# A change to a kernel

A Trainium2 kernel in Tile. Each change is traced through the code before it is run; then its result is given, and at the end why.

## The inputs

From the reference program:

~~~python
D_MODEL = 1024
BATCH = 1
SEQ = 512
DEPTH = 1
ATTN_HEADS = 8
ATTN_HEAD_DIM = 64
ATTN_QK = ATTN_HEADS * 2 * ATTN_HEAD_DIM
ATTN_V = ATTN_HEADS * 2 * ATTN_HEAD_DIM
Q_BLOCK = 128
REL_BUCKETS = 32
REL_MAX_DIST = 128
SSM_EXPAND = 2
SSM_INNER = SSM_EXPAND * D_MODEL
SSM_HEAD_DIM = 64
SSM_HEADS = SSM_INNER // SSM_HEAD_DIM
SSM_GROUPS = 8
SSM_HEADS_PER_GROUP = SSM_HEADS // SSM_GROUPS
SSM_STATE = 128
SSM_CONV = 4
SSM_CHUNK = 128
SSM_CONV_DIM = SSM_INNER + 2 * SSM_GROUPS * SSM_STATE
FFN_DIM = ((8 * D_MODEL // 3 + 127) // 128) * 128
FFN_CONV = 3
N_BRANCHES = 2
IN_PROJ_SIZES = (ATTN_QK, ATTN_QK, ATTN_V, SSM_INNER, SSM_CONV_DIM, 2 * SSM_HEADS, N_BRANCHES * D_MODEL)
IN_PROJ_DIM = 2 * ATTN_QK + ATTN_V + SSM_INNER + SSM_CONV_DIM + 2 * SSM_HEADS + N_BRANCHES * D_MODEL
RMS_EPS = 1e-6
kernel_name = "hybrid_diffattn_bissd_convglu"
~~~

The reference program's inputs, by name, type and shape:

~~~text
x: float32 [1, 512, 1024]
norm1_w: float32 [1, 1024]
w_in: float32 [1, 1024, 11328]
q_norm_w: float32 [1, 64]
k_norm_w: float32 [1, 64]
rel_bias: float32 [32, 8]
lambda_q1: float32 [1, 64]
lambda_k1: float32 [1, 64]
lambda_q2: float32 [1, 64]
lambda_k2: float32 [1, 64]
subln_w: float32 [1, 128]
w_attn_out: float32 [1, 1024, 1024]
ssm_conv_w: float32 [1, 4, 4096]
ssm_conv_b: float32 [1, 4096]
dt_bias_f: float32 [1, 32]
a_log_f: float32 [1, 32]
dt_bias_b: float32 [1, 32]
a_log_b: float32 [1, 32]
d_skip: float32 [1, 32]
ssm_norm_w: float32 [1, 2048]
w_ssm_out: float32 [1, 2048, 1024]
w_out: float32 [1, 1024, 1024]
norm2_w: float32 [1, 1024]
w_ffn_up: float32 [1, 1024, 5632]
ffn_conv_w: float32 [1, 3, 5632]
ffn_conv_b: float32 [1, 5632]
w_ffn_down: float32 [1, 2816, 1024]
~~~

## The kernel

This version passes the check below. Parts that the changes do not touch are left out, as marked.

~~~python
from contextlib import ExitStack
import concourse.bass as bass
import concourse.tile as tile
from concourse import mybir
from concourse.masks import make_identity
from concourse._compat import with_exitstack
F32 = mybir.dt.float32
F32R = mybir.dt.float32r
I32 = mybir.dt.int32
AF = mybir.ActivationFunctionType
ALU = mybir.AluOpType
AX = mybir.AxisListType
ADD, SUB, MUL, MAX, MIN = ALU.add, ALU.subtract, ALU.mult, ALU.max, ALU.min
P = 128
T = 512
D = 1024
NT = T // P
KD = D // P
HEADS = 8
GROUPS = 8
GH = 4
# ... lines 22 to 25 left out
CW = 256
HW = 512
C_Q, C_K, C_V, C_Z, C_X, C_B, C_C, C_DT, C_GA, C_GS = (
# ... lines 29 to 39 left out
def hybrid_block_kernel(ctx: ExitStack, tc, x, w_in, w_attn, w_ssm, w_out, w_up, w_down,
# ... lines 41 to 48 left out
    dram = ctx.enter_context(tc.tile_pool(name="dram", bufs=1, space=bass.MemoryType.DRAM))
    hstack = ExitStack()
    hpool = hstack.enter_context(pool("hbig"))
    V, A, G, PE, SY = nc.vector, nc.scalar, nc.gpsimd, nc.tensor, nc.sync
    uid = [0]
    def nm(s):
        uid[0] += 1
        return f"{s}_{uid[0]}"
# ... lines 57 to 59 left out
    def open_banks(name, **banks):
        phase["stack"] = ExitStack()
        phase["pool"] = phase["stack"].enter_context(
            tc.tile_pool(name=name, bufs=1, space=PS, reuse_waits="tile"))
        phase["banks"] = banks
    def bank(tag):
        if tag not in phase["banks"]:
            tag = "t"
        return phase["pool"].tile([P, 512], F32, tag=tag, bufs=phase["banks"][tag], name=nm(tag))
# ... lines 69 to 88 left out
        for _ in range(3):
# ... lines 90 to 98 left out
        raw = wtile("raw", (nk, sum(s.shape[-1] for s in srcs)), F32, 3)
# ... lines 100 to 105 left out
    class RowChunk:
        def __init__(self, srcs, nk=KD, cw=CW, share=(), between=None):
            hk = 4 * CW // cw
            self.hk, self.parts = hk, []
            for k0 in range(0, nk, hk):
                n = min(hk, nk - k0)
                raw = load_raw(srcs, k0, n)
                if between and not k0:
                    between()
                hi, lo = wtile("whi", (n, cw), F32R, 3), wtile("wlo", (n, cw), F32R, 3)
                A.copy(hi, raw)
                (G if k0 in share else V).tensor_tensor(lo, raw, f(hi), SUB)
                self.parts.append((hi, lo))
        def h(self, kt):
            return self.parts[kt // self.hk][0][:, kt % self.hk, :]
        def l(self, kt):
            return self.parts[kt // self.hk][1][:, kt % self.hk, :]
    class ColChunk:
        def __init__(self, srcs, nk=KD):
            raws = [(k0, min(4, nk - k0), load_raw(srcs, k0, min(4, nk - k0))) for k0 in range(0, nk, 4)]
            self.parts = []
            for j in range(2):
                hi, lo = wtile("whi", (nk, P), F32R, 3), wtile("wlo", (nk, P), F32R, 3)
                for k0, n, raw in raws:
                    src = raw[:, :, j * P:(j + 1) * P]
                    A.copy(hi[:, k0:k0 + n, :], src)
                    V.tensor_tensor(lo[:, k0:k0 + n, :], src, f(hi[:, k0:k0 + n, :]), SUB)
                self.parts.append((hi, lo))
        def h(self, j, kt):
            return self.parts[j][0][:, kt, :]
        def l(self, j, kt):
            return self.parts[j][1][:, kt, :]
    def wview(w):
        return w.rearrange("(kt p) c -> p kt c", p=P)
    w_in_v, w_attn_v, w_ssm_v, w_out_v, w_up_v, w_down_v = map(
        wview, (w_in, w_attn, w_ssm, w_out, w_up, w_down))
    def wcols(v, c0, n=CW):
        return v[:, :, c0:c0 + n]
    class Split:
        def __init__(self, his, los, per):
            self.per, self.hi, self.lo = per, his, los
        def h(self, kt, t0=0, n=T):
            return self.hi[kt // self.per][:, kt % self.per, t0:t0 + n]
        def l(self, kt, t0=0, n=T):
            return self.lo[kt // self.per][:, kt % self.per, t0:t0 + n]
    def mm3(ps, lhi, llo, rhi, rlo, first, last):
        PE.matmul(ps, lhsT=lhi, rhs=rhi, start=first, stop=False)
        PE.matmul(ps, lhsT=lhi, rhs=rlo, start=False, stop=False)
        PE.matmul(ps, lhsT=llo, rhs=rhi, start=False, stop=last)
    def feat(w, j, act, nk=KD, k0=0):
        return last_of(feat_steps(w, j, act, nk, k0))
    def feat_steps(w, j, act, nk=KD, k0=0):
        ps = bank("mm")
        for kt in range(nk):
            mm3(ps, w.h(j, kt), w.l(j, kt), act.h(k0 + kt), act.l(k0 + kt), kt == 0, kt == nk - 1)
            yield 0.64
        return ps
    def feat2(w, j, act, nk=KD):
        ps = bank("mm")
# ... lines 165 to 169 left out
    def token(w, act, tb, nk=KD):
        return last_of(token_steps(w, act, tb, nk))
    def token_steps(w, act, tb, nk=KD):
        ps = bank("mm")[:, :CW]
        for kt in range(nk):
# ... lines 175 to 177 left out
    def mk_h():
        return hpool.tile([P, 4, T], F32R, tag="h", bufs=4, name=nm("h"))
    def mk_yo():
        return yopool.tile([P, 2, T], F32R, tag="yo", bufs=8, name=nm("yo"))
    def mk_yb(tag="yb"):
        return yopool.tile([P, 2, T], F32, tag=tag, bufs={"yb": 4, "yo": 8}[tag], name=nm("yb"))
    def norm_transpose(xw, xsrc, rstd, nrow, dst, tb):
        for q in range(2):
# ... lines 186 to 191 left out
            for b in range(4 // per):
                kt = 4 * q + b * per
                src = ps[:, b * per * P:(b + 1) * per * P].rearrange("p (k t) -> p k t", t=P)
                hi = dst.hi[kt // per][:, kt % per:kt % per + per, tb * P:(tb + 1) * P]
                lo = dst.lo[kt // per][:, kt % per:kt % per + per, tb * P:(tb + 1) * P]
# ... lines 197 to 199 left out
    def run(gen):
        for _ in gen:
            pass
# ... lines 203 to 208 left out
    def weave(main, fill, ratio):
        owed = 0.0
        for _ in main:
            owed += ratio
            while owed >= 1.0:
                owed -= 1.0
                next(fill, None)
        run(fill)
    def chain(*gens):
        for g in gens:
            yield from g
# ... lines 220 to 224 left out
    hT = Split([mk_h(), mk_h()], [mk_h(), mk_h()], 4)
    xt = [wide() for _ in range(NT)]
# ... lines 227 to 230 left out
    for _ in range(2):
        ps = bank("mm")
# ... lines 233 to 238 left out
        PE.matmul(n1row[q], lhsT=one1, rhs=n1r[:, q * 512:(q + 1) * 512], start=True, stop=True)
    def norm1(tb):
        sq = wide("yo")
# ... lines 242 to 253 left out
    rows = cpool.tile([P, 4 * 64 + 32], F32, name="rows")
    nlam = cpool.tile([P, 1], F32, name="nlam")
    acsD = dram.tile([GROUPS, NT, 2, GH, P], F32, name="acsD")
    mixD = dram.tile([KD, P, T], F32, name="mixD")
    dtk = cpool.tile([P, NT, 64], F32, name="dtk")
    acs = cpool.tile([P, NT, 64], F32, name="acs")
    eacs = cpool.tile([P, NT, 64], F32, name="eacs")
    elast = cpool.tile([P, NT, 64], F32, name="elast")
    wst = cpool.tile([P, NT, 64], F32, name="wst")
    hd = cpool.tile([64, 2], F32, name="hd")
    na = cpool.tile([64, 1], F32, name="na")
    def table(sp):
# ... lines 266 to 275 left out
        SY.dma_start(tabD, tb_sb)
    def parameters(sp):
        SY.dma_start(pp, pp_d)
        SY.dma_start(rows, rows_d.to_broadcast([P, 4 * 64 + 32]))
        SY.dma_start(hd, hd_d)
        pr = sp.tile([P, 2, 64], F32, name="pr")
        lv = rows[:, 0:256].rearrange("p (a b d) -> p a b d", a=2, b=2)
        G.tensor_tensor(pr, lv[:, :, 0, :], lv[:, :, 1, :], MUL)
        ls = sp.tile([P, 2], F32, name="ls")
        V.tensor_reduce(ls, pr, AX.X, ADD)
        A.activation(ls, ls, AF.Exp)
        V.tensor_tensor(nlam, ls[:, 1:2], ls[:, 0:1], SUB)
        V.tensor_scalar(nlam, nlam, -LAMBDA_INIT, None, ADD)
        G.tensor_scalar(pp[:, O_CW:O_SN], pp[:, O_CW:O_SN], 0.5, None, MUL)
        for w in range(3):
            c = O_FW + w * 2 * NF
            G.tensor_scalar(pp[:, c:c + NF], pp[:, c:c + NF], 0.5, None, MUL)
        G.tensor_scalar(pp[:, O_FB:O_FB + NF], pp[:, O_FB:O_FB + NF], 0.5, None, MUL)
        G.tensor_scalar(pp[:, O_QN:O_QN + 1], pp[:, O_QN:O_QN + 1], -0.125, None, MUL)
        G.tensor_scalar(pp[:, O_SUB:O_SUB + 1], pp[:, O_SUB:O_SUB + 1], 1.0 - LAMBDA_INIT, None, MUL)
    def gate_of(dst, ps):
        A.activation(dst, ps, AF.Tanh, scale=0.5)
    o_hi, o_lo = [], []
    gate_a = [None] * 4
    def dt_part(ap):
        wdt = ColChunk([wcols(w_in_v, C_DT, CW)])
        ps = yield from feat_steps(wdt, 0, hT)
        big = [wide("yo") for _ in range(3)]
# ... lines 304 to 307 left out
        A.activation(u, u, AF.Exp, scale=-1.0)
# ... lines 309 to 312 left out
        A.activation(t2, t, AF.Square)
        A.activation(p_, t2, AF.Copy, scale=1.0 / 13.0)
# ... lines 315 to 317 left out
        V.tensor_scalar(xx, xx, 0.0, None, MAX)
        V.scalar_tensor_tensor(p_, p_, 2.0, xx, MUL, ADD)
        A.activation(na, hd[:, 1:2], AF.Exp)
# ... lines 321 to 323 left out
        G.memset(one, 1.0)
        G.memset(one[:, 0:T:P], 0.0)
        V.tensor_tensor_scan(acf[0:32], one[0:32], da[0:32], 0.0, MUL, ADD)
        V.tensor_tensor_scan(acf[32:64, ::-1], one[32:64], da[32:64, ::-1], 0.0, MUL, ADD)
        for d in range(2):
            for g in range(GROUPS):
                r0 = d * 32 + g * GH
                SY.dma_start(acsD[g, :, d].rearrange("c h l -> h c l"),
                             acf[r0:r0 + GH].rearrange("h (c l) -> h c l", l=P))
        yield None
        for src, dst in ((dtf, dtk), (acf, acs)):
            ps = bank("tq")
            for c in range(NT):
                PE.transpose(ps[:, c * 64:(c + 1) * 64], src[:, c * P:(c + 1) * P], ident[:64, :64])
            V.tensor_copy(dst.rearrange("p c h -> p (c h)"), ps[:, :256])
        A.activation(eacs, acs, AF.Exp)
        sel = halves[5][:, :2 * P].rearrange("p (d l) -> p d l", d=2)
        G.memset(sel, 1.0)
        for d, row in ((0, P - 1), (1, 0)):
            G.affine_select(out=sel[:, d, :], in_=sel[:, d, :], pattern=[[0, P]], compare_op=ALU.is_equal,
                            fill=0.0, base=-row, channel_multiplier=1)
        yield None
        ps = bank("tq")
        psv = ps[:, :256].rearrange("p (c h) -> p c h", h=64)
        for d in range(2):
            for c in range(NT):
                PE.matmul(psv[:, c, d * 32:(d + 1) * 32], lhsT=sel[:, d, :], rhs=acs[:, c, d * 32:(d + 1) * 32],
                          start=True, stop=True)
        A.activation(elast, psv, AF.Exp)
# ... lines 353 to 359 stand in the diff
            ssq = ap.tile([P, 2, 16], F32, tag="ssq", bufs=2, name=nm("ssq"))
            qk = []
            for i, c0 in enumerate((C_Q, C_K)):
                if i or w is None:
                    w = RowChunk([wcols(w_in_v, c0 + hp * CW)])
                qt = ap.tile([P, NT, CW], F32, tag="qk", bufs=4, name=nm("qk"))
                qk.append(qt)
                for tb in range(NT):
                    ps = yield from token_steps(w, hT, tb)
                    A.copy(qt[:, tb, :], ps)
                    sq = ap.tile([P, CW], F32, tag="sq", bufs=2, name=nm("sq"))
                    A.activation(sq, ps, AF.Square)
                    V.tensor_reduce(ssq[:, i, tb * 4:(tb + 1) * 4],
                                    sq.rearrange("p (m d) -> p m d", d=64), AX.X, ADD)
                    yield 0.0
                r = rstd_of(ssq[:, i, :], 16, 64)
                v3 = qt.rearrange("p t (m d) -> p (t m) d", d=64)
                V.tensor_tensor(v3, v3, r.unsqueeze(2).broadcast_to([P, 16, 64]), MUL)
            w = RowChunk([wcols(w_in_v, C_V + hp * CW)])
            vt = ap.tile([P, NT, CW], F32, tag="v", bufs=2, name=nm("v"))
            pairs[hp] = (qk, vt)
            for tb in range(NT):
                ps = yield from token_steps(w, hT, tb)
                A.copy(vt[:, tb, :], ps)
                yield 0.0
            v_done.add(hp)
        def head_prep(h, i, parts):
            qk, _ = pairs[h // 2]
            ps = bank("tq")
            hh = h % 2
            for tb in range(NT):
                PE.transpose(ps[:, tb * P:(tb + 1) * P], qk[i][:, tb, hh * P:(hh + 1) * P], ident)
            hi = ap.tile([P, T], F32R, tag="qkh", bufs=4, name=nm("qkh"))
            lo = ap.tile([P, T], F32R, tag="qkl", bufs=4, name=nm("qkl"))
            hv_, lv_ = (hi[:, ::-1], lo[:, ::-1]) if i == 0 else (hi, lo)
            w = col((O_QN, O_KN)[i])
            A.activation(hv_, ps, AF.Copy, scale=w)
            V.scalar_tensor_tensor(lv_, ps, w, f(hv_), MUL, SUB)
            parts.append((hi, lo))
        def head_start(h):
            bias = ap.tile([P, 896], F32, tag="bias", bufs=2, name=nm("bias"))
            SY.dma_start(bias, bass.AP(tensor=tabD.tensor, offset=tabD.offset + h * 1024, ap=[[1, P], [1, 896]]))
            osb = ap.tile([P, NT, P], F32, tag="osb", bufs=2, name=nm("osb"))
            oss = ap.tile([P, NT], F32, tag="oss", bufs=2, name=nm("oss"))
            return bias, [], osb, oss
        probs, attT = {}, {}
        def logits(h, qb0, state):
            (qh, ql), (kh, kl) = state[1]
            lgs = [[bank("lg") for _ in range(2)] for _ in range(2)]
            for qb in (qb0, qb0 + 1):
                qs = slice(qb * P, (qb + 1) * P)
                for i, (a, b) in enumerate(((qh, kh), (qh, kl), (ql, kh))):
                    for m in range(2):
                        mp = slice(m * 64, m * 64 + 64)
                        PE.matmul(lgs[qb - qb0][m], lhsT=a[mp, qs], rhs=b[mp, :], start=(i == 0), stop=(i == 2))
            for qb in (qb0, qb0 + 1):
                softmaxes(h, qb, state, lgs[qb - qb0])
        def softmaxes(h, qb, state, lgs):
            bias = state[0]
            mn, sm, rs = (ap.tile([P, 2], F32, tag=t, bufs=6, name=nm(t)) for t in ("mn", "smx", "rs"))
            pe = []
            for m in range(2):
                ps = lgs[m]
                lg = ap.tile([P, T], F32, tag="lg", bufs=10, name=nm("lg"))
                V.tensor_tensor_reduce(lg, ps, bias[:, qb * P:qb * P + T], 1.0, 3.0e38, ADD, MIN, mn[:, m:m + 1])
                pe.append(lg)
            for m in range(2):
                A.activation(pe[m], pe[m], AF.Exp, scale=-1.0, bias=mn[:, m:m + 1], accum_out=sm[:, m:m + 1])
            V.reciprocal(rs, sm)
            V.tensor_tensor(rs[:, 1:2], rs[:, 1:2], nlam, MUL)
            A.activation(pe[1], pe[1], AF.Copy, scale=rs[:, 1:2])
            V.scalar_tensor_tensor(pe[0], pe[0], rs[:, 0:1], pe[1], MUL, ADD)
            probs[h, qb] = pe[0]
        def prob_transpose(h, qb):
            ps = bank("ta")
            for kb in range(NT):
                PE.transpose(ps[:, kb * P:(kb + 1) * P], probs[h, qb][:, kb * P:(kb + 1) * P], ident)
            attT[h, qb] = at = ap.tile([P, T], F32, tag="at", bufs=2, name=nm("at"))
            A.copy(at, ps)
        def times_v(h, qb, state):
            _, _, osb, oss = state
# ... lines 441 to 446 left out
            sq = ap.tile([P, P], F32, tag="osq", bufs=2, name=nm("osq"))
            A.activation(sq, po, AF.Square, accum_out=oss[:, qb:qb + 1])
        def head_end(h, state):
            _, _, osb, oss = state
# ... lines 451 to 459 left out
            hi, lo = o_hi[-1][:, hh, ::-1], o_lo[-1][:, hh, ::-1]
            A.activation(hi, ps, AF.Copy, scale=col(O_SUB))
            V.scalar_tensor_tensor(lo, ps, col(O_SUB), f(hi), MUL, SUB)
        def attend(fill):
            STAGES = {"av": 0.86, "tr": 0.43, "qk": 1.95, "end": 0.43, "prep": 0.43}
            NEVER, SLOT, HOLD = 1.0e9, 1.5, 2.5
            states, done, normed, clock = {}, {}, {0: 6.0}, 0.0
            used = [-9.0, -9.0]
            nxt = dict.fromkeys(STAGES, 0)
            def after(stage, i, lag):
                return 0.0 if i < 0 else done[stage, i] + lag if (stage, i) in done else NEVER
            def when(stage):
                i = nxt[stage]
                if stage == "prep":
                    h = i // 2
                    if h == HEADS:
                        return NEVER
                    return max(normed.get(h // 2, NEVER), after("qk", 2 * h - 2, 0.0), after("end", h - 2, 0.0),
                               after("prep", i - 1, SLOT), after("end", nxt["end"] - 1, SLOT))
                if stage == "end":
                    if i == HEADS:
                        return NEVER
                    return max(after("av", NT * i + NT - 1, 7.5), after("prep", nxt["prep"] - 1, SLOT))
                if stage == "qk":
                    if i == HEADS * NT // 2:
                        return NEVER
                    return max(after("prep", i // 2 * 2 + 1, 2.2), after("qk", i - 1, 6.0),
                               after("tr", 2 * i - NT + 1, 0.0))
                if i == HEADS * NT:
                    return NEVER
                if stage == "tr":
                    return max(after("qk", i // 2, (11.0, 14.0)[i % 2]), after("tr", i - 1, 2.0))
                if i // (2 * NT) not in v_done:
                    return NEVER
                return max(after("tr", i, 4.2), after("av", i - 1, 1.2))
            def emit(stage):
                i = nxt[stage]
                h, qb = divmod(2 * i if stage == "qk" else i, NT)
                if stage == "prep":
                    if i % 2 == 0:
                        states[i // 2] = head_start(i // 2)
                    head_prep(i // 2, i % 2, states[i // 2][1])
                elif stage == "qk":
                    logits(h, qb, states[h])
                elif stage == "tr":
                    prob_transpose(h, qb)
                elif stage == "av":
                    times_v(h, qb, states[h])
                else:
                    head_end(i, states[i])
                nxt[stage] += 1
            while nxt["end"] < HEADS:
                for hp in pairs:
                    normed.setdefault(hp, clock + 7.0)
                ready = {stage: max(when(stage), 0.0 if stage == "qk" else used[-2] + HOLD) for stage in STAGES}
                stage = next((x for x in STAGES if ready[x] <= clock), None)
                if stage:
                    emit(stage)
                    clock += STAGES[stage]
                    done[stage, nxt[stage] - 1] = clock
                    if stage != "qk":
                        used.append(clock)
                    continue
                step = next(fill, None)
                clock = min(ready.values()) if step is None else clock + step
            run(fill)
        def dt_mixed(fill, dt, lag):
            owed = lag
            for step in fill:
                yield step
                owed += step
                if owed < lag:
                    continue
                owed = 0.0
                for step in dt:
                    if step is None:
                        break
                    yield step
            run(dt)
        def gate_attn():
            for cb in range(4):
                w = ColChunk([wcols(w_in_v, C_GA + cb * CW)])
                gate_a[cb] = mk_yb()
                for j in range(2):
                    ps = yield from feat_steps(w, j, hT)
                    gate_of(gate_a[cb][:, j, :], ps)
                    yield 0.0
        norm1(0)
        def load_x(tb):
            SY.dma_start(xt[tb], x[tb * P:(tb + 1) * P, :])
        first = project(0, RowChunk([wcols(w_in_v, C_Q)], share=(0,), between=lambda: load_x(1)))
        for tb in range(2, NT):
            load_x(tb)
        for tb in range(1, NT):
            norm1(tb)
        table(ap)
        while not pairs:
            next(first)
        parameters(ap)
# ... lines 559 to 580 stand in the diff
            V.scalar_tensor_tensor(a[:, 1:], ps[:, :T - 1], col(O_CW + 32 + ct), a[:, 1:], MUL, ADD)
            V.scalar_tensor_tensor(a[:, 2:], ps[:, :T - 2], col(O_CW + ct), a[:, 2:], MUL, ADD)
            V.scalar_tensor_tensor(a[:, :T - 1], ps[:, 1:], col(O_CW + 3 * 32 + ct), a[:, :T - 1], MUL, ADD)
            th = ap.tile([P, T], F32, tag="th", bufs=2, name=nm("th"))
            A.activation(th, a, AF.Tanh)
            V.scalar_tensor_tensor(a, th, 1.0, a, ADD, MUL)
# ... lines 587 to 713 stand in the diff
                A.activation(hi[:, j, :], ps, AF.Copy, scale=w)
# ... lines 715 to 754 stand in the diff
            SY.dma_start(m, mixD[kt])
            s, g = S_acc[kt // 2][:, kt % 2, :], gate_s[kt // 2][:, kt % 2, :]
            V.scalar_tensor_tensor(s, g, 1.0, s, ADD, MUL)
            V.tensor_tensor(s, s, m, ADD)
        def finish(kt, s, ps):
            g = gate_s[kt // 2][:, kt % 2, :]
            V.scalar_tensor_tensor(g, g, 1.0, ps, ADD, MUL)
            G.tensor_tensor(s, s, g, ADD)
# ... lines 763 to 771 stand in the diff
        for hf in range(2):
            for k0 in range(0, KD, 2):
                raw = load_raw([wcols(w_out_v, hf * HW, HW)], k0, 2)
                hi = sp.tile([P, 2, HW], F32R, name=nm("woh"))
                lo = sp.tile([P, 2, HW], F32R, name=nm("wol"))
                A.copy(hi, raw)
                V.tensor_tensor(lo, raw, f(hi), SUB)
                wo.append((hi, lo))
        n2row = sp.tile([P, D], F32, name="n2row")
        SY.dma_start(n2row, nw_d[1:2, :].to_broadcast([P, D]))
        for tb in range(NT):
            SY.dma_start(x2[tb], x[tb * P:(tb + 1) * P, :])
        h2 = Split([mk_yo() for _ in range(4)], [mk_yo() for _ in range(4)], 2)
        for tb in range(NT):
            ss2 = small.tile([P, 2], F32, tag="ss2", bufs=2, name=nm("ss2"))
            sq = sp.tile([P, D], F32, tag="sq", bufs=2, name=nm("sq"))
            for hf in range(2):
                ps = bank("mm")
                for kt in range(KD):
                    hi, lo = wo[4 * hf + kt // 2]
                    mm3(ps, mixed.h(kt, tb * P, P), mixed.l(kt, tb * P, P), hi[:, kt % 2, :], lo[:, kt % 2, :],
                        kt == 0, kt == KD - 1)
                c = HALVES[hf]
                V.scalar_tensor_tensor(x2[tb][:, c], ps, 0.5, x2[tb][:, c], MUL, ADD)
                A.activation(sq[:, c], x2[tb][:, c], AF.Square, accum_out=ss2[:, hf:hf + 1])
            ss = small.tile([P, 1], F32, tag="ss", bufs=2, name=nm("ss"))
            V.tensor_tensor(ss, ss2[:, 0:1], ss2[:, 1:2], ADD)
            norm_transpose(sq, x2[tb], rstd_of(ss, 1, D), [n2row[:, c] for c in HALVES], h2, tb)
# ... lines 800 to 804 left out
    act = Split([mk_act() for _ in range(NF // 2)], [mk_act() for _ in range(NF // 2)], 2)
    def conv3(ps, ct, tag):
        a = fpool.tile([P, T], F32, tag=tag, bufs=2, name=nm(tag))
        A.activation(a, ps, AF.Identity, bias=col(O_FB + ct), scale=col(O_FW + 2 * NF + ct))
        V.scalar_tensor_tensor(a[:, 1:], ps[:, :T - 1], col(O_FW + ct), a[:, 1:], MUL, ADD)
        V.scalar_tensor_tensor(a[:, :T - 1], ps[:, 1:], col(O_FW + 4 * NF + ct), a[:, :T - 1], MUL, ADD)
        return a
    for cb in range(NF // 2):
        wg = ColChunk([wcols(w_up_v, cb * CW)])
        gates = []
        for j in range(2):
            a = conv3((feat2 if cb == j == 0 else feat)(wg, j, h2), 2 * cb + j, "ga")
            th = fpool.tile([P, T], F32, tag="th", bufs=2, name=nm("th"))
            A.activation(th, a, AF.Tanh)
            V.scalar_tensor_tensor(a, th, 1.0, a, ADD, MUL)
            gates.append(a)
        wu = ColChunk([wcols(w_up_v, FFN + cb * CW)])
        for j in range(2):
            kt = 2 * cb + j
            a = conv3(feat(wu, j, h2), NF + kt, "va")
# ... lines 825 to 831 stand in the diff
        for kt0 in range(0, NF, 2):
            wd = RowChunk([w_down_v[:, kt0:kt0 + 2, c0:c0 + HW]], 2, HW)
            for tb in range(NT):
                for kt in range(kt0, kt0 + 2):
                    mm3(pso[tb], act.h(kt, tb * P, P), act.l(kt, tb * P, P),
                        wd.h(kt - kt0), wd.l(kt - kt0), kt == 0, kt == NF - 1)
        for tb in range(NT):
            for c in (slice(c0, c0 + CW), slice(c0 + CW, c0 + HW)):
                V.tensor_tensor(x2[tb][:, c], pso[tb][:, c.start - c0:c.stop - c0], x2[tb][:, c], ADD)
                SY.dma_start(out[tb * P:(tb + 1) * P, c], x2[tb][:, c])
def _one_hot_buckets():
    import math
    import numpy as np
    half, exact, max_dist = 16, 8, 128
    rel = np.arange(-511, 513)
# ... lines 847 to 853 left out
def _pack(i):
# ... lines 855 to 866 left out
    rows = np.concatenate([a["lambda_q1"], a["lambda_k1"], a["lambda_q2"], a["lambda_k2"], a["d_skip"]], axis=1)
# ... lines 868 to 870 left out
    return {"x": a["x"][0], "w_in": a["w_in"][0], "w_attn": a["w_attn_out"][0], "w_ssm": a["w_ssm_out"][0],
            "w_out": a["w_out"][0], "w_up": a["w_ffn_up"][0], "w_down": a["w_ffn_down"][0],
            "pp": pp, "nw": nw, "rows": rows, "hd": hd, "relb": a["rel_bias"], "onehot": _one_hot_buckets()}
# ... lines 874 to 882 left out
def kernel(**inputs):
    import numpy as np
    from concourse.bass_utils import run_bass_kernel_spmd
# ... lines 886 to 889 left out
~~~

## The check

Each version is built for the chip and then run in the instruction-level simulator with its race detector on. The run must end, and the outputs must be finite and agree with the reference within bounds. A version can fail by a data race, a semaphore race, a deadlock, NaN or inf, wrong values, a read of memory that it has not written, or a refusal by the build. The simulator fills memory that was never written with NaN and refuses most reads of bytes that still belong to an earlier tile. Tile gives a tile its slot at its first write; tiles of one tag take their slots in the order in which the code first writes them, while other ready work may be reordered; a deadlock over slots is found when the kernel is built. The race detector takes semaphore waits and drains, with what follows from them, as order. Queue order serves between TensorE's matmuls and transposes, except in the row-tile case below; on another engine it does not order a compute instruction's write after an earlier compute instruction's read, whatever the distance. It also counts as data races, when nothing orders them, two engines on one PSUM bank and 32-partition quadrant, reads included; two matmuls from different row tiles of one tiling mode into one bank and quadrant; and two Pool instructions in which different Q7 cores both read or both write the same 16 partitions, the cores being counted from each operand's start partition. A wait on an engine's compute instruction covers its earlier compute instructions. Most reads of SBUF or PSUM bytes last written under another tensor's name are refused, padding included.

## Change 1, to the kernel above

~~~diff
--- before.py
+++ after.py
@@ -353,7 +353,9 @@
         V.tensor_tensor(wst, psv, acs, SUB)
         A.activation(wst, wst, AF.Exp)
         V.tensor_tensor(wst, wst, dtk, MUL)
-        V.tensor_scalar(acs, acs, -1.0, None, MUL)
+        V.tensor_scalar(dtk, dtk, 1.0e-37, None, MAX)
+        A.activation(dtk, dtk, AF.Ln)
+        V.tensor_tensor(acs, dtk, acs, SUB)
     with pool("attn", side="right", reuse_waits="tile") as ap:
         pairs, v_done = {}, set()
         def project(hp, w=None):
@@ -559,22 +561,23 @@
         with tc.manual_schedule(engines={mybir.EngineType.PE}):
             attend(chain(first, dt_mixed(project(1), dt_part(ap), 15.0), project(2), project(3), gate_attn()))
     phase["stack"].close()
-    open_banks("psum2", mm=3, lg=2, ta=1, av=1, tq=1)
+    open_banks("psum2", mm=4, lg=2, t=2)
     ctx.enter_context(phase["stack"])
-    def attn_out():
-        oT = Split(o_hi, o_lo, 2)
-        for cb in range(4):
-            w = ColChunk([wcols(w_attn_v, cb * CW)])
-            for j in range(2):
-                ps = feat(w, j, oT)
-                g = gate_a[cb][:, j, :]
-                V.scalar_tensor_tensor(g, g, 1.0, ps, ADD, MUL)
-                SY.dma_start(mixD[2 * cb + j], g)
-                yield
     y_hi, y_lo = [], []
     S_acc, gate_s = [None] * 4, [None] * 4
     with pool("ssd", side="right", reuse_waits="tile") as ap:
-        ctxs = {}
+        now, done = [0.0], {}
+        feats, ctxs, szs, decays = {}, {}, {}, {}
+        def attn_out():
+            oT = Split(o_hi, o_lo, 2)
+            for cb in range(4):
+                w = ColChunk([wcols(w_attn_v, cb * CW)])
+                for j in range(2):
+                    ps = yield from feat_steps(w, j, oT)
+                    g = gate_a[cb][:, j, :]
+                    V.scalar_tensor_tensor(g, g, 1.0, ps, ADD, MUL)
+                    SY.dma_start(mixD[2 * cb + j], g)
+                    yield "block"
         def conv_silu(ps, ct, tag, bufs):
             a = ap.tile([P, T], F32, tag=tag, bufs=bufs, name=nm(tag))
             A.activation(a, ps, AF.Identity, bias=col(O_CB + ct), scale=col(O_CW + 2 * 32 + ct))
@@ -587,127 +590,175 @@
             return a
         def ssd_prep(g):
             w = ColChunk([wcols(w_in_v, C_B + g * P, P), wcols(w_in_v, C_C + g * P, P)])
-            BT = conv_silu(feat(w, 0, hT), 16 + g, "bc", 4)
-            yield
-            CT = conv_silu(feat(w, 1, hT), 24 + g, "bc", 4)
-            yield
+            out_ = []
+            for j in range(2):
+                ps = yield from feat_steps(w, j, hT)
+                out_.append(conv_silu(ps, 16 + 8 * j + g, "bc", 4))
+                yield "block"
+            feats["bc", g] = out_
+            done["bc", g] = now[0]
+            w = ColChunk([wcols(w_in_v, C_X + g * CW)])
+            out_ = []
+            for j in range(2):
+                ps = yield from feat_steps(w, j, hT)
+                out_.append(conv_silu(ps, 2 * g + j, "xf", 2))
+                yield "block"
+            feats["x", g] = out_
+            done["x", g] = now[0]
+        def z_gate(g):
+            for i in range(2):
+                szs[g + i] = ap.tile([P, NT, CW], F32, tag="sz", bufs=3, name=nm("sz"))
+            pss = [bank("mm") for _ in range(NT)]
+            for k0 in range(0, KD, 2):
+                w = RowChunk([w_in_v[:, k0:k0 + 2, C_Z + g * CW:C_Z + (g + 2) * CW]], 2, HW)
+                for tb in range(NT):
+                    for kt in range(k0, k0 + 2):
+                        mm3(pss[tb], hT.h(kt, tb * P, P), hT.l(kt, tb * P, P), w.h(kt - k0), w.l(kt - k0),
+                            kt == 0, kt == KD - 1)
+                        yield 0.68
+                    if k0 == KD - 2:
+                        for i in range(2):
+                            sz, ps = szs[g + i][:, tb, :], pss[tb][:, i * CW:(i + 1) * CW]
+                            A.activation(sz, ps, AF.Tanh, scale=0.5)
+                            V.scalar_tensor_tensor(sz, sz, 1.0, ps, ADD, MUL)
+                yield "block"
+            done["z", g] = done["z", g + 1] = now[0]
+        def ssm_out(q, finish=None):
+            while len(y_hi) < 2 * q + 2:
+                yield "wait"
+            act = Split(y_hi[2 * q:2 * q + 2], y_lo[2 * q:2 * q + 2], 2)
+            for cb in range(4):
+                w = ColChunk([w_ssm_v[:, 4 * q:4 * q + 4, cb * CW:(cb + 1) * CW]], 4)
+                if q == 0:
+                    S_acc[cb] = mk_yb()
+                for j in range(2):
+                    s = S_acc[cb][:, j, :]
+                    ps = yield from feat_steps(w, j, act, 4)
+                    if q == 0:
+                        A.copy(s, ps)
+                    elif finish:
+                        finish(2 * cb + j, s, ps)
+                    else:
+                        V.tensor_tensor(s, ps, s, ADD)
+                yield "block"
+        def gate_ssd():
+            for cb in range(4):
+                w = ColChunk([wcols(w_in_v, C_GS + cb * CW)])
+                gate_s[cb] = mk_yb("yo")
+                for j in range(2):
+                    ps = yield from feat_steps(w, j, hT)
+                    gate_of(gate_s[cb][:, j, :], ps)
+                    yield "block"
+        def hv(apx, c, d, g):
+            return apx[:, c, d * 32 + g * GH:d * 32 + g * GH + GH]
+        def heads(apx):
+            return apx.rearrange("p (h q) -> p h q", q=64)
+        def decay(i):
+            if i >= GROUPS * NT:
+                return
+            g, c = divmod(i, NT)
+            E = decays[i] = ap.tile([P, 2, GH, P], F32, tag="E", bufs=2, name=nm("E"))
+            G.dma_start(E.rearrange("p d h l -> p (d h l)"),
+                        acsD[g, c].rearrange("(o d) h l -> o (d h l)", o=1).to_broadcast([P, 2 * GH * P]))
+            for d, sgn in ((0, 1), (1, -1)):
+                G.affine_select(out=E[:, d], in_=E[:, d], pattern=[[0, GH], [sgn, P]], compare_op=ALU.is_ge,
+                                fill=-1.0e30, base=0, channel_multiplier=-sgn)
+                for h in range(GH):
+                    s = d * 32 + g * GH + h
+                    A.activation(E[:, d, h, :], E[:, d, h, :], AF.Exp, bias=acs[:, c, s:s + 1])
+            V.tensor_tensor(E[:, 0], E[:, 0], E[:, 1], ADD)
+        def b_tokens(g):
+            BT, CT = feats["bc", g]
             btok = ap.tile([P, NT, P], F32, tag="btok", bufs=2, name=nm("btok"))
-            ps = bank("tq")
+            cb = ap.tile([P, NT, P], F32, tag="cb", bufs=2, name=nm("cb"))
+            ps, ps2 = bank("t"), bank("t")
             for c in range(NT):
                 PE.transpose(ps[:, c * P:(c + 1) * P], BT[:, c * P:(c + 1) * P], ident)
             A.copy(btok.rearrange("p c n -> p (c n)"), ps)
-            cb = ap.tile([P, NT, P], F32, tag="cb", bufs=2, name=nm("cb"))
-            ps = bank("ta")
             for c in range(NT):
-                PE.matmul(ps[:, c * P:(c + 1) * P], lhsT=BT[:, c * P:(c + 1) * P], rhs=CT[:, c * P:(c + 1) * P],
+                PE.matmul(ps2[:, c * P:(c + 1) * P], lhsT=BT[:, c * P:(c + 1) * P], rhs=CT[:, c * P:(c + 1) * P],
                           start=True, stop=True)
-            A.copy(cb.rearrange("p c l -> p (c l)"), ps)
-            w = ColChunk([wcols(w_in_v, C_X + g * CW)])
-            xf = []
-            for j in range(2):
-                xf.append(conv_silu(feat(w, j, hT), 2 * g + j, "xf", 2))
-                yield
+            A.copy(cb.rearrange("p c l -> p (c l)"), ps2)
+            ctxs[g] = [CT, btok, cb]
+        CONTRIB = ((0, 0), (3, 1), (1, 0), (1, 1), (2, 0), (2, 1))
+        def x_tokens(g):
+            xf = feats["x", g]
             xtok = ap.tile([P, NT, CW], F32, tag="xtok", bufs=2, name=nm("xtok"))
             for c2 in range(2):
-                ps = bank("tq")
+                ps = bank("t")
                 for ci in range(2):
                     for j in range(2):
                         c = 2 * c2 + ci
                         PE.transpose(ps[:, (2 * ci + j) * P:(2 * ci + j + 1) * P], xf[j][:, c * P:(c + 1) * P], ident)
                 A.copy(xtok[:, 2 * c2:2 * c2 + 2, :].rearrange("p c n -> p (c n)"), ps)
-            w = RowChunk([wcols(w_in_v, C_Z + g * CW)])
-            sz = ap.tile([P, NT, CW], F32, tag="sz", bufs=2, name=nm("sz"))
-            for tb in range(NT):
-                ps = token(w, hT, tb)
-                A.activation(sz[:, tb, :], ps, AF.Tanh, scale=0.5)
-                V.scalar_tensor_tensor(sz[:, tb, :], sz[:, tb, :], 1.0, ps, ADD, MUL)
-                if tb % 2:
-                    yield
-            ctxs[g] = (CT, btok, cb, xtok, sz)
-        def ssd_group(g):
-            CT, btok, cb, xtok, sz = ctxs[g]
-            h0 = g * GH
+            xw = ap.tile([P, 6, CW], F32, tag="xw", bufs=1, name=nm("xw"))
+            for i, (c, d) in enumerate(CONTRIB):
+                G.tensor_tensor(heads(xw[:, i, :]), heads(xtok[:, c, :]),
+                                hv(wst, c, d, g).unsqueeze(2).broadcast_to([P, GH, 64]), MUL)
+            ctxs[g] += [xtok, xw]
+        def states(g):
+            CT, btok, cb, xtok, xw = ctxs[g]
             S = ap.tile([P, 6, CW], F32, tag="S", bufs=1, name=nm("S"))
-            def hv(apx, c, d):
-                return apx[:, c, d * 32 + h0:d * 32 + h0 + GH]
-            def heads(apx):
-                return apx.rearrange("p (h q) -> p h q", q=64)
-            def contribution(c, dirs):
-                xw = ap.tile([P, 2, CW], F32, tag="xw", bufs=2, name=nm("xw"))
-                for i, d in enumerate(dirs):
-                    G.tensor_tensor(heads(xw[:, i, :]), heads(xtok[:, c, :]),
-                                    hv(wst, c, d).unsqueeze(2).broadcast_to([P, GH, 64]), MUL)
-                ps = bank("av")
-                n = len(dirs) * CW
-                PE.matmul(ps[:, :n], lhsT=btok[:, c, :], rhs=xw.rearrange("p d q -> p (d q)")[:, :n],
+            pa, p1, p2 = bank("t"), bank("lg"), bank("lg")
+            PE.matmul(pa[:, :CW], lhsT=btok[:, 0, :], rhs=xw[:, 0, :], start=True, stop=True)
+            PE.matmul(pa[:, CW:], lhsT=btok[:, 3, :], rhs=xw[:, 1, :], start=True, stop=True)
+            for ps, c in ((p1, 1), (p2, 2)):
+                PE.matmul(ps, lhsT=btok[:, c, :], rhs=xw[:, 2 * c:2 * c + 2, :].rearrange("p d q -> p (d q)"),
                           start=True, stop=True)
-                return ps
             def carry(dst, prev, c, d, ps):
-                e = hv(elast, c, d)
+                e = hv(elast, c, d, g)
                 for h in range(GH):
                     s = slice(h * 64, (h + 1) * 64)
                     V.scalar_tensor_tensor(dst[:, s], prev[:, s], e[:, h:h + 1], ps[:, s], MUL, ADD)
-            ps = contribution(0, (0,))
-            A.copy(S[:, 1, :], ps[:, :CW])
-            ps = contribution(3, (1,))
-            A.copy(S[:, 4, :], ps[:, :CW])
-            ps = contribution(1, (0, 1))
-            carry(S[:, 3, :], S[:, 1, :], 1, 0, ps[:, :CW])
-            A.copy(S[:, 0, :], ps[:, CW:])
-            ps = contribution(2, (0, 1))
-            carry(S[:, 5, :], S[:, 3, :], 2, 0, ps[:, :CW])
-            carry(S[:, 2, :], S[:, 4, :], 2, 1, ps[:, CW:])
-            e = hv(elast, 1, 1)
+            A.copy(S[:, 1, :], pa[:, :CW])
+            A.copy(S[:, 4, :], pa[:, CW:])
+            carry(S[:, 2, :], S[:, 4, :], 2, 1, p2[:, CW:])
+            carry(S[:, 0, :], S[:, 2, :], 1, 1, p1[:, CW:])
+            carry(S[:, 3, :], S[:, 1, :], 1, 0, p1[:, :CW])
+            carry(S[:, 5, :], S[:, 3, :], 2, 0, p2[:, :CW])
+            ctxs[g].append(S)
+        def chunk(i):
+            g, c = divmod(i, NT)
+            CT, btok, cb, xtok, xw, S = ctxs[g]
+            h0 = g * GH
+            if c == 0:
+                ctxs["y", g] = (ap.tile([P, NT, CW], F32, tag="yz", bufs=1, name=nm("yz")),
+                                ap.tile([P, NT], F32, tag="yss", bufs=2, name=nm("yss")))
+            yz, yss = ctxs["y", g]
+            y = yz[:, c, :]
+            G.tensor_tensor(heads(y), heads(xtok[:, c, :]),
+                            rows[:, 256 + h0:256 + h0 + GH].unsqueeze(2).broadcast_to([P, GH, 64]), MUL)
+            W = decays.pop(i)[:, 0]
+            py, pi = bank("lg")[:, :CW], bank("lg")
+            i0, dirs = ((0, (1,)), (1, (0, 1)), (3, (0, 1)), (5, (0,)))[c]
+            n = len(dirs) * CW
+            PE.matmul(pi[:, :n], lhsT=CT[:, c * P:(c + 1) * P],
+                      rhs=S[:, i0:i0 + len(dirs), :].rearrange("p d q -> p (d q)"), start=True, stop=True)
             for h in range(GH):
                 s = slice(h * 64, (h + 1) * 64)
-                V.scalar_tensor_tensor(S[:, 0, s], S[:, 2, s], e[:, h:h + 1], S[:, 0, s], MUL, ADD)
-            yield
-            yz = ap.tile([P, NT, CW], F32, tag="yz", bufs=2, name=nm("yz"))
-            yss = ap.tile([P, NT], F32, tag="yss", bufs=2, name=nm("yss"))
-            for c in range(NT):
-                E = ap.tile([P, 2, GH, P], F32, tag="E", bufs=2, name=nm("E"))
-                SY.dma_start(E.rearrange("p d h l -> p (d h l)"),
-                             acsD[g, c].rearrange("(o d) h l -> o (d h l)", o=1).to_broadcast([P, 2 * GH * P]))
-                for d, sgn in ((0, 1), (1, -1)):
-                    G.affine_select(out=E[:, d], in_=E[:, d], pattern=[[0, GH], [sgn, P]], compare_op=ALU.is_ge,
-                                    fill=-1.0e30, base=0, channel_multiplier=-sgn)
-                    for h in range(GH):
-                        s = d * 32 + h0 + h
-                        A.activation(E[:, d, h, :], E[:, d, h, :], AF.Exp, bias=acs[:, c, s:s + 1])
-                W = ap.tile([P, GH, P], F32, tag="W", bufs=2, name=nm("W"))
-                for h in range(GH):
-                    s = h0 + h
-                    A.activation(E[:, 1, h, :], E[:, 1, h, :], AF.Copy, scale=dtk[:, c, 32 + s:33 + s])
-                    V.scalar_tensor_tensor(W[:, h, :], E[:, 0, h, :], dtk[:, c, s:s + 1], E[:, 1, h, :], MUL, ADD)
-                V.tensor_tensor(W, W, cb[:, c, :].unsqueeze(1).broadcast_to([P, GH, P]), MUL)
-                y = yz[:, c, :]
-                G.tensor_tensor(heads(y), heads(xtok[:, c, :]),
-                                rows[:, 256 + h0:256 + h0 + GH].unsqueeze(2).broadcast_to([P, GH, 64]), MUL)
-                py = bank("lg")[:, :CW]
+                PE.matmul(py[:, s], lhsT=W[:, h, :], rhs=xtok[:, c, s], start=True, stop=True)
+            V.tensor_tensor(y, y, py, ADD)
+            for k, d in enumerate(dirs):
+                e = hv(eacs, c, d, g)
                 for h in range(GH):
                     s = slice(h * 64, (h + 1) * 64)
-                    PE.matmul(py[:, s], lhsT=W[:, h, :], rhs=xtok[:, c, s], start=True, stop=True)
-                pi = bank("lg")
-                i0, dirs = ((0, (1,)), (1, (0, 1)), (3, (0, 1)), (5, (0,)))[c]
-                n = len(dirs) * CW
-                PE.matmul(pi[:, :n], lhsT=CT[:, c * P:(c + 1) * P],
-                          rhs=S[:, i0:i0 + len(dirs), :].rearrange("p d q -> p (d q)"), start=True, stop=True)
-                V.tensor_tensor(y, y, py, ADD)
-                for i, d in enumerate(dirs):
-                    e = hv(eacs, c, d)
-                    for h in range(GH):
-                        s = slice(h * 64, (h + 1) * 64)
-                        V.scalar_tensor_tensor(y[:, s], pi[:, i * CW + h * 64:i * CW + (h + 1) * 64], e[:, h:h + 1],
-                                               y[:, s], MUL, ADD)
-                V.scalar_tensor_tensor(y, y, 0.5, sz[:, c, :], MUL, MUL)
-                sq = ap.tile([P, CW], F32, tag="ysq", bufs=1, name=nm("ysq"))
-                A.activation(sq, y, AF.Square, accum_out=yss[:, c:c + 1])
-                yield
+                    V.scalar_tensor_tensor(y[:, s], pi[:, k * CW + h * 64:k * CW + (h + 1) * 64], e[:, h:h + 1],
+                                           y[:, s], MUL, ADD)
+            V.scalar_tensor_tensor(y, y, 0.5, szs[g][:, c, :], MUL, MUL)
+            sq = ap.tile([P, CW], F32, tag="ysq", bufs=1, name=nm("ysq"))
+            A.activation(sq, y, AF.Square, accum_out=yss[:, c:c + 1])
+        def weigh(i):
+            if i < GROUPS * NT:
+                g, c = divmod(i, NT)
+                W = decays[i][:, 0]
+                V.tensor_tensor(W, W, ctxs[g][2][:, c, :].unsqueeze(1).broadcast_to([P, GH, P]), MUL)
+        def y_out(g):
+            yz, yss = ctxs["y", g]
             r = rstd_newton(yss, NT, CW)
             V.tensor_tensor(yz, yz, r.unsqueeze(2).broadcast_to([P, NT, CW]), MUL)
             hi, lo = mk_yo(), mk_yo()
             for j in range(2):
-                ps = bank("tq")
+                ps = bank("t")
                 for c in range(NT):
                     PE.transpose(ps[:, c * P:(c + 1) * P], yz[:, c, j * P:(j + 1) * P], ident)
                 w = col(O_SN + 2 * g + j)
@@ -715,40 +766,59 @@
                 V.scalar_tensor_tensor(lo[:, j, :], ps, w, f(hi[:, j, :]), MUL, SUB)
             y_hi.append(hi)
             y_lo.append(lo)
-        def ssm_out(q, finish=None):
-            act = Split(y_hi[2 * q:2 * q + 2], y_lo[2 * q:2 * q + 2], 2)
-            for cb in range(4):
-                w = ColChunk([w_ssm_v[:, 4 * q:4 * q + 4, cb * CW:(cb + 1) * CW]], 4)
-                if q == 0:
-                    S_acc[cb] = mk_yb()
-                for j in range(2):
-                    s = S_acc[cb][:, j, :]
-                    ps = feat(w, j, act, 4)
-                    if q == 0:
-                        A.copy(s, ps)
-                    elif finish:
-                        finish(2 * cb + j, s, ps)
+        def direct(fill):
+            STEPS = {"bt": (b_tokens, 1.4, GROUPS), "xt": (x_tokens, 0.9, GROUPS), "st": (states, 2.6, GROUPS),
+                     "y": (chunk, 1.6, GROUPS * NT), "yt": (y_out, 0.9, GROUPS)}
+            NEVER = 1.0e9
+            nxt = dict.fromkeys(STEPS, 0)
+            clock, t_used = 0.0, -9.0
+            def after(step, i, lag):
+                return 0.0 if i < 0 else done[step, i] + lag if (step, i) in done else NEVER
+            def when(step):
+                i = nxt[step]
+                if i == STEPS[step][2]:
+                    return NEVER
+                if step == "bt":
+                    t = max(after("bc", i, 7.5), after("st", i - 2, 0.0), after("y", NT * (i - 1) - 1, 0.0))
+                elif step == "xt":
+                    t = max(after("x", i, 7.5), after("bt", i, 0.0), after("st", i - 1, 0.0),
+                            after("y", NT * (i - 1) - 1, 0.0))
+                elif step == "st":
+                    t = max(after("bt", i, 4.0), after("xt", i, 7.5), after("y", NT * i - 1, 3.5))
+                elif step == "y":
+                    g, c = divmod(i, NT)
+                    return max(after("st", g, 6.5), after("y", i - 1, 8.5), after("z", g, 2.0),
+                               after("yt", g - 1, 0.0), after("w", i, 4.0))
+                else:
+                    t = after("y", NT * i + NT - 1, 9.0)
+                return max(t, t_used + 2.5)
+            decay(0)
+            decay(1)
+            while nxt["yt"] < GROUPS:
+                now[0] = clock
+                i = nxt["y"]
+                for k in (i, i + 1):
+                    if k in decays and ("w", k) not in done and ("bt", k // NT) in done:
+                        weigh(k)
+                        done["w", k] = clock
+                ready = {step: when(step) for step in STEPS}
+                step = next((x for x in STEPS if ready[x] <= clock), None)
+                if step:
+                    i = nxt[step]
+                    STEPS[step][0](i)
+                    if step == "y":
+                        decay(i + 2)
                     else:
-                        V.tensor_tensor(s, ps, s, ADD)
-                yield
-        def gate_ssd():
-            for cb in range(4):
-                w = ColChunk([wcols(w_in_v, C_GS + cb * CW)])
-                gate_s[cb] = mk_yb("yo")
-                for j in range(2):
-                    gate_of(gate_s[cb][:, j, :], feat(w, j, hT))
-                    yield
-        first = ssd_prep(0)
-        next(first)
-        next(first)
-        weave(attn_out(), first, 0.5)
-        for g in range(GROUPS):
-            fill = [ssd_prep(g + 1)] if g + 1 < GROUPS else [gate_ssd()]
-            n = 6 if g + 1 < GROUPS else 8
-            if g >= 2 and g % 2 == 0:
-                fill.append(ssm_out(g // 2 - 1))
-                n += 4
-            weave(ssd_group(g), chain(*fill), n / 5)
+                        t_used = clock + STEPS[step][1]
+                    clock += STEPS[step][1]
+                    nxt[step] += 1
+                    done[step, i] = clock
+                    continue
+                t = next(fill, None)
+                if t == "block":
+                    continue
+                clock = min(ready.values()) if t in (None, "wait") else clock + t
+            run(fill)
         mixed = Split([mk_h(), mk_h()], [mk_h(), mk_h()], 4)
         def base(kt):
             m = ap.tile([P, T], F32, tag="th", bufs=2, name=nm("mixa"))
@@ -763,9 +833,30 @@
             hi, lo = mixed.h(kt), mixed.l(kt)
             A.copy(hi, s)
             V.tensor_tensor(lo, s, f(hi), SUB)
-        for kt in range(KD):
-            base(kt)
-        run(ssm_out(3, finish))
+        def bases():
+            for kt in range(KD):
+                base(kt)
+            yield "block"
+        def blocks(gen, n):
+            while n:
+                step = next(gen, None)
+                if step is None:
+                    return
+                yield step
+                n -= step == "block"
+        attn, first = attn_out(), ssd_prep(0)
+        order = [blocks(first, 2), blocks(attn, 1), first, blocks(attn, 1), z_gate(0), blocks(attn, 2)]
+        for g in range(GROUPS):
+            order.append(ssd_prep(g + 1) if g + 1 < GROUPS else gate_ssd())
+            if g == 0:
+                order.append(attn)
+            elif g % 2 == 0:
+                order.append(ssm_out(g // 2 - 1))
+            elif g + 1 < GROUPS:
+                order.append(z_gate(g + 1))
+        order += [bases(), ssm_out(3, finish)]
+        with tc.manual_schedule(engines={mybir.EngineType.PE}):
+            direct(chain(*order))
     x2 = [wide() for _ in range(NT)]
     with pool("norm2", side="right", reuse_waits="tile") as sp:
         wo = []
@@ -825,7 +916,7 @@
             V.tensor_tensor(a, a, gates[j], MUL)
             A.copy(act.h(kt), a)
             V.tensor_tensor(act.l(kt), a, f(act.h(kt)), SUB)
-    banks = ("mm", "mm", "mm", "lg", "lg", "ta", "av", "tq")
+    banks = ("mm", "mm", "mm", "mm", "lg", "lg", "t", "t")
     for hf in range(2):
         c0 = hf * HW
         pso = [bank(banks[4 * hf + tb]) for tb in range(NT)]
~~~

### Trace

**Step 1. Hunks in order.**
- `dt_part` tail: `dtk` becomes its clamped log and `acs` becomes ln dt − acs.
- `open_banks("psum2", mm=4, lg=2, t=2)`: 8 banks; `ta`, `av` and `tq` now fall back to `t`.
- `attn_out` becomes a step generator inside `ssd`; it reads `o_hi`/`o_lo` and writes `gate_a` and `mixD`.
- `ssd_prep` splits into feature steps (`bc` 4, `xf` 2), `b_tokens` and `x_tokens`.
- `z_gate`: four `mm` banks at once, `sz` 3.
- `decay`/`weigh`/`chunk`/`states`/`y_out`: `E` 2, `xw` 1, `S` 1, `yz` 1; the E load moves to the Pool queue.
- `direct` emits by a model clock. `order` lists the fill, under `manual_schedule` for PE.
- Tail: the list of bank tags for `pso`.

**Step 2. Decay arithmetic.** Does the log form keep the values? Before: dt_s·exp(A_l − A_s). Now: exp(A_l + ln dt_s − A_s), with the bias at `acs[:, c, s:s + 1]`, s = d*32+g*GH+h, the columns the old scales used. `wst` and `eacs` are computed above from the old `dtk` and `acs`. The clamp 1e-37 gives about −85, which is finite. Masked entries at −1e30 give exp = 0. The two directions are then added and multiplied by `cb`, as before. The values agree.

**Step 3. PSUM count.** 4+2+2 = 8. The tail list has four `mm`, two `lg` and two `t`, so hf 0 takes `mm`×4 and hf 1 takes `lg`,`lg`,`t`,`t`. Each fits. In `z_gate` the four `mm` banks are held across yields, but `direct`'s own steps use only `t` and `lg`, and the fill is one serial chain, so no other `mm` request comes inside it.

**Step 4. State recurrence.** S slots: 1 = fwd c0, 4 = bwd c3, 2 = 4·e + p2 bwd, 0 = 2·e + p1 bwd, 3 = 1·e + p1 fwd, 5 = 3·e + p2 fwd. `CONTRIB` puts (1,0),(1,1) at xw 2,3 and (2,0),(2,1) at 4,5, which matches `xw[:, 2 * c:2 * c + 2, :]` for c = 1, 2. All six slots are written before `chunk` reads them.

**Step 5. Run the model clock, since PE follows emission order.** Costs: `feat_steps` 8·0.64 = 5.12; `z_gate` 32·0.68 = 21.76.
- `blocks(first, 2)`: 0 → 10.2. One attn block → 15.4. `first` resumes and sets done bc0 = 15.4.
- bt0 at about 23 → 24.4 (`after("bc", i, 7.5)`); w0 and w1 follow. x0 is done at about 27.
- Second attn block → 32. `z_gate(0)` starts; xt0 at about 34.7, st0 at about 43.3 → 46; z0 is done at about 57.4.
- `blocks(attn, 2)`: y0 at about 59.4 → 61. These end at about 69. Four of the eight attn blocks are emitted.
- `ssd_prep(1)`: 69 → about 96. In it y1 is done about 71, y2 about 81, bt1 about 90, y3 about 92.
- x1 is done at about 96, and then the remaining `attn` runs: 4·5.12 = 20.5 of fill, ending at about 121 once the interleaved steps are counted.

**Step 6. Ring tags on that clock.** `ssd_prep(2)` starts at about 121 and reuses the `bc` slots of group 0, whose last reader y3 was emitted near 92: clear. `z_gate(2)` (about 148) puts sz3 in sz0's slot, also free. `z_gate(4)` puts sz5 in sz2's slot after y8..y11 (about 209), with the gate starting near 253. `ssm_out(0)` starts near 200, after yt0 and yt1, so "wait" does not send the clock to NEVER. `S` and `xw`, with one buffer each, are guarded by `after("y", NT * i - 1, 3.5)` and `after("st", i - 1, 0.0)`.

**Step 7. The `yo` tag.** What slots does `y_out(0)` take? `hi, lo = mk_yo(), mk_yo()` uses tag `yo` with `bufs=8`. The outputs of attention are four hi and four lo tiles of [P, 2, T] F32R, read by `oT = Split(o_hi, o_lo, 2)`. Their creating line in `head_end` is left out; the shape, the need to outlive the `attn` pool and the type fit `mk_yo`, so eight of eight slots are taken. Every block of `attn_out` reads all eight through kt = 0..7, so the first of them is free only after the early kt of the eighth block.
The removed code ended `attn_out` by `weave(attn_out(), first, 0.5)` before any `ssd_group`, so the slots were free by then. The new `direct` has no such condition: "yt" asks only `after("y", NT * i + NT - 1, 9.0)` and the transpose spacing.

**Step 8. Place `y_out(0)` against the last attn block.** y3 is done about 92, so yt0 is emitted at about 101 → 102. Attn blocks 5 to 8 span about 96 to 121, and block 8 starts near 115. Thus `y_out(0)` is emitted with roughly three attn blocks still to come. Rounding of 0.64 per step cannot bridge 14.

**Step 9. Does that only delay, or close a cycle?** In `y_out(0)` both j take a bank `t`, filling both. Bank j=0 is freed by `A.activation(hi[:, j, :], ps, AF.Copy, scale=w)` and the `lo` subtract. The hi write is the first write of a ninth `yo` tile, so it waits for an `o_hi` or `o_lo` slot, that is, for attn block 8's matmuls. The next step that `direct` itself emits is `x_tokens(1)` at about 104 (x1 + 7.5; t_used + 2.5), whose `bank("t")` transpose needs one of those two banks. PE order is fixed by `tc.manual_schedule(engines={mybir.EngineType.PE})`, so attn block 8 stands behind that transpose. The cycle is: transpose waits for bank `t`, the bank waits for the hi write, the hi write waits for the `yo` slot, the slot waits for block 8, and block 8 waits for the transpose.

**Step 10. Is the cycle sensitive to the order of yt0 and xt1?** If xt1 came first at about 103.5, yt0 would follow near 107 and `states(1)` near 113 would ask `bank("t")` for `pa`, still before block 8. The same cycle closes. ACT and VectorE may be reordered, but the two writes lack a slot whatever their order.

**Step 11. Remaining places.** The Pool-queue load of E reads contiguous DRAM rows without cast or transpose, legal there. `bases` reads `gate_s`, set by `gate_ssd` before it in `order`. Operands of the new `V`/`A` calls are SBUF or one PSUM input.

**Step 12. Weighing.** The arithmetic, banks and other rings close. The one fault is the slot cycle over `yo` and `t`, fixed by emission order and thus met on every schedule when the kernel is built. It rests on one unseen line, the allocation of `o_hi`/`o_lo`, which the shapes strongly suggest. The forecast is a deadlock found at build.

Verdict before the run: it deadlocks (chance of passing: 14 in 100).

### Result

The version deadlocked.

~~~text
DeadlockException: Deadlock detected!
Tile E_897_4782 (needed by I-4783, InstDMACopy from kernel.py::661) is waiting for a slot of tag 'E' of pool 'ssd' (bufs=2); all of that tag's slots are held by E_831_4353, E_851_4471.
Tile whi_887_4733 (needed by I-4735, InstTensorCopy from kernel.py::131) is waiting for a slot of tag 'whi' of pool 'weights' (bufs=3); all of that tag's slots are held by whi_858_4519, whi_875_4635, whi_877_4641.
Tile raw_904_4849 (needed by I-4850, InstDMACopy from kernel.py::103) is waiting for a slot of tag 'raw' of pool 'weights' (bufs=3); all of that tag's slots are held by raw_885_4727, raw_886_4730, raw_903_4847.
Tile yo_865_4578 (needed by I-4585, InstActivation from kernel.py::765) is waiting for a slot of tag 'yo' of pool 'yo' (bufs=8); all of that tag's slots are held by yo_235_1312, yo_236_1313, yo_408_2136, yo_409_2137, yo_568_2886, yo_569_2887, yo_710_3486, yo_711_3487.
Tile t_870_4607 (needed by I-4608, InstMatmult from kernel.py::692) is waiting for a slot of tag 't' of pool 'psum2' (bufs=2); all of that tag's slots are held by t_867_4580, t_868_4587.
If the tiles on a line above must be live at the same time, raise bufs= for their tag or give some of them another tag.
  line 978, in kernel: nc = _build(arrays)
  line 971, in _build: with tile.TileContext(nc, schedule_with_timeline_sim=True) as tc:
~~~

## Trying a fix

Steps 7 to 9 found this fault. The message's eight `yo` holders, yo_235 to yo_711, are the attention outputs; yo_865 at line 765 is the first write of `y_out(0)`, and t_870 at line 692 is the transpose of `x_tokens(1)`, with t_867 and t_868 held. A repair has to emit "yt" after `attn_out` ends.

~~~diff
--- before.py
+++ after.py
@@ -579,4 +579,5 @@
                     SY.dma_start(mixD[2 * cb + j], g)
                     yield "block"
+            done["attn", 0] = now[0]
         def conv_silu(ps, ct, tag, bufs):
             a = ap.tile([P, T], F32, tag=tag, bufs=bufs, name=nm(tag))
@@ -791,5 +792,5 @@
                                after("yt", g - 1, 0.0), after("w", i, 4.0))
                 else:
-                    t = after("y", NT * i + NT - 1, 9.0)
+                    t = max(after("y", NT * i + NT - 1, 9.0), after("attn", 0, 0.0))
                 return max(t, t_used + 2.5)
             decay(0)
~~~

`y_out(0)` now follows every attention matmul in PE order, so its `yo` slots can free and both `t` banks drain. The fill reaches the end of `attn_out` without it. Later "yt" steps need `z_gate(4)` and `z_gate(6)`, which follow `ssm_out(0)` and `ssm_out(1)`. y4 moves little, to about 121, and the `sz` and `bc` reuses keep their margins. A hidden ring fault or a race never yet simulated remains the risk; passing is likelier than not. Chance of passing: 72 in 100.

The patched version passed the check.

The run confirms that holding `y_out(0)` back until `attn_out` ends breaks the cycle; it was simulated, not run on a chip. The statement before the patch that a repair has to emit "yt" after `attn_out` ends is too strict. `y_out(0)` needs two `yo` slots, and if they are those of `o_hi[0]` and `o_lo[0]`, their last readers are the matmuls of kt 0 and 1 of block 8. Emitting "yt" after those would do. Two more `yo` buffers, or another tag for the new tiles, would also give the writes a slot if SBUF has the room, which the printed parts do not show. The patch cures the fault for the check. It moves `y_out(0)` behind the last attention block on the model clock, and `x_tokens(1)` and `states(1)` now come before it. That the `yo` holders are the attention outputs rests on a left-out line. For the next reuse of the `yo` slots the order already holds: `z_gate(4)`, which `y_out(4)` needs, follows `ssm_out(0)`, which reads the tiles of groups 0 and 1.

## Why change 1 failed

The deciding rule is that a tile takes its slot at its first write while PE order stays fixed, so the matmuls that free the slot must be emitted before any transpose that needs a bank held by that write. It comes from the stated Tile rules and `tc.manual_schedule`. The earlier kernel finished `weave(attn_out(), first, 0.5)` before any `ssd_group`.

On a chip. The build stops while the instructions are being ordered, so no program exists and nothing reaches a chip.

The trace in hindsight. The forecast was right. Step 9 decided it, joining the `yo` slot to the `t` bank through fixed PE order, with steps 7 and 8 supplying the slots and the times. The mechanism holds, but some times are off. Steps 5 and 8 take the times at which chunks are emitted as the times at which they are done: y3 is emitted at about 91.7 and done at about 93.3, since `done` is set after its cost of 1.6. Recounted: four blocks of `attn_out` remain at about 96, `y_out(0)` comes at about 103, `x_tokens(1)` at about 106.4 and block 8 at about 113, so the gap is about 10, not 14. The order is unchanged. Step 7 rested on the left-out allocation in `head_end`; the message confirms that eight older `yo` tiles hold every slot. It also settles step 10's doubt: the transpose at line 692 waits behind the two banks of `y_out(0)`, so "yt" came before "xt".

To carry over. When a change replaces a finished loop by a clock that interleaves steps under fixed PE order, check for each ring whether the last reader of the old tiles is emitted before the first write of the new ones. Check also whether that waiting write holds a PSUM bank that PE needs sooner.
